# A change to a kernel

A Trainium2 kernel in Tile. Each change is traced through the code before it is run; then its result is given, and at the end why.

## The inputs

From the reference program:

~~~python
D_MODEL = 1024
BATCH = 1
SEQ = 1024
DEPTH = 2
HEAD_DIM = 64
DIFF_HEADS = D_MODEL // (4 * HEAD_DIM)
FOX_HEADS = D_MODEL // (2 * HEAD_DIM)
DIFF_QK = DIFF_HEADS * 2 * HEAD_DIM
DIFF_V = DIFF_HEADS * 2 * HEAD_DIM
FOX_QK = FOX_HEADS * HEAD_DIM
FOX_V = FOX_HEADS * HEAD_DIM
ATTN_IN_SPLIT = (DIFF_QK, DIFF_QK, DIFF_V, FOX_QK, FOX_QK, FOX_V, FOX_HEADS)
ATTN_IN_WIDTH = sum(ATTN_IN_SPLIT)
ATTN_OUT_WIDTH = DIFF_V + FOX_V
Q_BLOCK = 128
FORGET_BIAS_INIT = 3.0
RNN_BLOCK_W = 128
RNN_WIDTH = (4 * D_MODEL // 3) // RNN_BLOCK_W * RNN_BLOCK_W
RNN_BLOCKS = RNN_WIDTH // RNN_BLOCK_W
CONV_WIDTH = 4
RG_C = 8.0
D_FF = 4 * D_MODEL
PLE_DIM = 256
N_ATTN_LAYERS = (DEPTH + 1) // 2
N_REC_LAYERS = DEPTH // 2
NORM_EPS = 1e-6
SUBLN_EPS = 1e-5
kernel_name = "hybrid_diff_fox_rglru_block"
~~~

The reference program's inputs, by name, type and shape:

~~~text
x: float32 [1, 1024, 1024]
p: float32 [2, 1, 1024, 256]
ln_mix_pre: float32 [2, 1024]
ln_mix_post: float32 [2, 1024]
ln_mlp_pre: float32 [2, 1024]
ln_mlp_post: float32 [2, 1024]
mlp_w_up: float32 [2, 1024, 4096]
mlp_w_down: float32 [2, 4096, 1024]
ple_w_proj: float32 [2, 256, 1024]
ple_norm: float32 [2, 1024]
ple_w_gate: float32 [2, 1024, 1024]
attn_w_in: float32 [1, 1024, 3080]
attn_b_forget: float32 [1, 8]
attn_w_out: float32 [1, 1024, 1024]
diff_lambda_q1: float32 [1, 64]
diff_lambda_k1: float32 [1, 64]
diff_lambda_q2: float32 [1, 64]
diff_lambda_k2: float32 [1, 64]
diff_subln: float32 [1, 128]
rec_w_in: float32 [1, 1024, 2560]
rec_conv_w: float32 [1, 4, 1280]
rec_conv_b: float32 [1, 1280]
rec_wx: float32 [1, 10, 128, 128]
rec_bx: float32 [1, 1280]
rec_wa: float32 [1, 10, 128, 128]
rec_ba: float32 [1, 1280]
rec_a_param: float32 [1, 1280]
rec_w_out: float32 [1, 1280, 1024]
~~~

## The kernel

This version passes the check below.

~~~python
import math
from contextlib import ExitStack
import concourse.bass as bass
import concourse.tile as tile
from concourse import bass_utils, mybir
from concourse.masks import make_identity
from concourse._compat import with_exitstack
F32 = mybir.dt.float32
F32R = mybir.dt.float32r
BF16 = mybir.dt.bfloat16
AF = mybir.ActivationFunctionType
ALU = mybir.AluOpType
PSUM = bass.MemoryType.PSUM
DRAM = bass.MemoryType.DRAM
P = 128
S = 1024
D = 1024
NT = S // P
KB = D // P
HD = 64
DH = 4
FH = 8
PD = 256
FF = 4096
RW = 1280
RB = RW // P
EPS = 1e-6
SUB_EPS = 1e-5
LAM_INIT = 0.8 - 0.6 * math.exp(-0.3 * 0)
NEG = -1.0e30
BIG = 3.0e38
WE = 1056
LEAD = 6
NPRE = 4
NLEAD = 8
@with_exitstack
def tile_hybrid_trunk(
    ctx: ExitStack,
    tc: tile.TileContext,
    x, p, ln_mix_pre, ln_mix_post, ln_mlp_pre, ln_mlp_post, mlp_w_up, mlp_w_down,
    ple_w_proj, ple_norm, ple_w_gate, attn_w_in, attn_b_forget, attn_w_out,
    diff_lambda_q1, diff_lambda_k1, diff_lambda_q2, diff_lambda_k2, diff_subln,
    rec_w_in, rec_conv_w, rec_conv_b, rec_wx, rec_bx, rec_wa, rec_ba,
    rec_a_param, rec_w_out,
    out,
    stop_after=None,
):
    nc = tc.nc
    def f32(ap):
        return ap.bitcast(F32)
    const = ctx.enter_context(tc.tile_pool(name="const", bufs=1))
    dram = ctx.enter_context(tc.tile_pool(name="dram", bufs=1, space=DRAM))
    upool = ctx.enter_context(tc.tile_pool(name="upool", bufs=1))
    wpool = ctx.enter_context(tc.tile_pool(name="wpool", bufs=3))
    rpool = ctx.enter_context(tc.tile_pool(name="rpool", bufs=4))
    ps = ctx.enter_context(tc.tile_pool(name="ps", bufs=2, space=PSUM))
    ident = const.tile([P, P], F32, name="ident")
    make_identity(nc, ident)
    nhalf = const.tile([P, 1], F32, name="nhalf")
    nc.vector.memset(nhalf, -0.5)
    one1 = const.tile([P, 1], F32, name="one1")
    nc.vector.memset(one1, 1.0)
    def row_tile():
        return rpool.tile([P, D], F32, name="row")
    u_h = [upool.tile([P, KB, 512], F32R, name=f"uh{t}") for t in range(2)]
    u_l = [upool.tile([P, KB, 512], F32R, name=f"ul{t}") for t in range(2)]
    hD = [dram.tile([P, D], F32, name=f"hD{t}") for t in range(NT)]
    eD = [[dram.tile([P, D], F32, name=f"eD{l}_{t}") for t in range(NT)] for l in range(2)]
    def bank(tag):
        return ps.tile([P, 512], F32, name=tag, bufs=2 if tag == "tp" else 1)
    turn_ = [0]
    def any_bank():
        turn_[0] += 1
        return bank(("mm", "tp", "av", "tp")[turn_[0] % 4])
    def split(dst_h, dst_l, src):
        nc.scalar.copy(out=dst_h, in_=src)
        nc.vector.tensor_tensor(out=dst_l, in0=src, in1=f32(dst_h), op=ALU.subtract)
    class W:
        pass
    wslots = [(wpool, "wA", 3)] * 3
    wcount = [0]
    def stage(src, a, n):
        raw = wpool.tile([P, WE], F32, name="wraw", bufs=2)
        pool, tag, nb = wslots[wcount[0] % len(wslots)]
        wcount[0] += 1
        wh = pool.tile([P, WE], F32R, name=tag + "h", bufs=nb)
        wl = pool.tile([P, WE], F32R, name=tag + "l", bufs=nb)
        tot = a * n
        nc.sync.dma_start(out=raw[:, :tot].rearrange("p (a n) -> p a n", n=n), in_=src)
        split(wh[:, :tot], wl[:, :tot], raw[:, :tot])
        w = W()
        w.h = wh[:, :tot].rearrange("p (a n) -> p a n", n=n)
        w.l = wl[:, :tot].rearrange("p (a n) -> p a n", n=n)
        return w
    def stage_k(wap, k0, nk, c0, ncol):
        src = wap[k0 * P:(k0 + nk) * P, c0:c0 + ncol].rearrange("(k q) c -> q k c", q=P)
        return stage(src, nk, ncol)
    def stage_row(wap, r0):
        return stage_k(wap, r0, 1, 0, D)
    def mm3(dst, lh, ll, rh, rl, start, stop):
        nc.tensor.matmul(dst, lh, rh, start=start, stop=False)
        nc.tensor.matmul(dst, lh, rl, start=False, stop=False)
        nc.tensor.matmul(dst, ll, rh, start=False, stop=stop)
    def feat_group(dst, w, th):
        for kb in range(KB):
            mm3(dst, w.h[:, kb, :], w.l[:, kb, :], u_h[th][:, kb, :], u_l[th][:, kb, :],
                kb == 0, kb == KB - 1)
    def tok_group(dst, tb, pick, kbs=range(KB), lhs=None, start=True, stop=True):
        th, j = divmod(tb, 4)
        sl = slice(j * P, (j + 1) * P)
        for kb in kbs:
            if lhs is None:
                lh, ll = u_h[th][:, kb, sl], u_l[th][:, kb, sl]
            else:
                lh, ll = lhs(kb, th, sl)
            rh, rl = pick(kb)
            mm3(dst, lh, ll, rh, rl, start and kb == kbs[0], stop and kb == kbs[-1])
    def rms(small, junk, src, n=D, eps=EPS, scale=1.0):
        ss = small.tile([P, 1], F32, name="ss", bufs=4)
        nc.scalar.activation(out=junk, in_=src, func=AF.Square, scale=scale, accum_out=ss)
        ms = small.tile([P, 1], F32, name="ms", bufs=4)
        nc.gpsimd.tensor_scalar(out=ms, in0=ss, scalar1=1.0 / n, scalar2=eps,
                                op0=ALU.mult, op1=ALU.add)
        rs = small.tile([P, 1], F32, name="rs", bufs=4)
        nc.gpsimd.tensor_tensor(out=rs, in0=ms, in1=nhalf, op=ALU.pow)
        return rs
    def scale_gain(dst, src, rs, g):
        nc.vector.scalar_tensor_tensor(out=dst, in0=src, scalar=rs, in1=g,
                                       op0=ALU.mult, op1=ALU.mult)
    def to_u(tb, n):
        th, j = divmod(tb, 4)
        for hf in range(2):
            tp = any_bank()
            for q in range(4):
                kb = hf * 4 + q
                nc.tensor.transpose(tp[:, q * P:(q + 1) * P], n[:, kb * P:(kb + 1) * P], ident)
            dh = u_h[th][:, hf * 4:(hf + 1) * 4, j * P:(j + 1) * P]
            dl = u_l[th][:, hf * 4:(hf + 1) * 4, j * P:(j + 1) * P]
            split(dh, dl, tp.rearrange("p (k t) -> p k t", t=P))
    pend = []
    def to_u_later(tb, n):
        pend.append((tb, n))
    def need_u(tbs):
        todo = [q for q in pend if q[0] in tbs]
        pend[:] = [q for q in pend if q[0] not in tbs]
        for tb, n in todo:
            to_u(tb, n)
    def drain(keep):
        need_u([q[0] for q in pend[:max(0, len(pend) - keep)]])
    def bcast_row(dst, row):
        nc.sync.dma_start(out=dst, in_=row.broadcast_to(list(dst.shape)))
    def log_sigmoid(dst, z, work):
        shp = list(z.shape)
        def t(n):
            return work.tile(shp, F32, name=f"ls_{n}")
        az, e, d, t1, t2, acc = t("az"), t("e"), t("d"), t("t1"), t("t2"), t("acc")
        nc.vector.scalar_tensor_tensor(out=az, in0=z, scalar=-1.0, in1=z, op0=ALU.mult, op1=ALU.max)
        nc.scalar.activation(out=e, in_=az, func=AF.Exp, scale=-1.0)
        nc.vector.tensor_scalar(out=d, in0=e, scalar1=2.0, scalar2=None, op0=ALU.add)
        nc.vector.reciprocal(out=d, in_=d)
        nc.vector.tensor_tensor(out=t1, in0=e, in1=d, op=ALU.mult)
        nc.vector.tensor_tensor(out=t2, in0=t1, in1=t1, op=ALU.mult)
        nc.vector.memset(acc, 1.0 / 17.0)
        for k in range(15, 0, -2):
            nc.vector.tensor_tensor(out=acc, in0=acc, in1=t2, op=ALU.mult)
            nc.vector.tensor_scalar(out=acc, in0=acc, scalar1=1.0 / k, scalar2=None, op0=ALU.add)
        nc.vector.tensor_tensor(out=acc, in0=acc, in1=t1, op=ALU.mult)
        nc.vector.tensor_scalar(out=d, in0=z, scalar1=0.0, scalar2=None, op0=ALU.min)
        nc.vector.scalar_tensor_tensor(out=dst, in0=acc, scalar=-2.0, in1=d, op0=ALU.mult, op1=ALU.add)
    cols = const.tile([P, 81], F32, name="cols")
    lsp = const.tile([P, RB], F32, name="lsp")
    nlsp = const.tile([P, RB], F32, name="nlsp")
    bfg = const.tile([P, FH], F32, name="bfg")
    neglam = const.tile([P, 1], F32, name="neglam")
    CW, CB, BX, BA, AP_, SUB = 0, 40, 50, 60, 70, 80
    rows = const.tile([81, P], F32, name="rows")
    def load_small():
        nc.sync.dma_start(out=rows[0:40, :], in_=rec_conv_w[0].rearrange("j (n q) -> (j n) q", q=P))
        for off, ap in ((CB, rec_conv_b), (BX, rec_bx), (BA, rec_ba), (AP_, rec_a_param)):
            nc.sync.dma_start(out=rows[off:off + RB, :], in_=ap[0].rearrange("(n q) -> n q", q=P))
        nc.sync.dma_start(out=rows[80:81, :], in_=diff_subln)
    def setup_small(work):
        tp = bank("tp")
        nc.tensor.transpose(tp[:, 0:81], rows, ident[0:81, 0:81])
        nc.scalar.copy(out=cols, in_=tp[:, 0:81])
        log_sigmoid(lsp, cols[:, AP_:AP_ + RB], work)
        nc.vector.tensor_scalar(out=lsp, in0=lsp, scalar1=8.0, scalar2=None, op0=ALU.mult)
        nc.vector.tensor_scalar(out=nlsp, in0=lsp, scalar1=-1.0, scalar2=None, op0=ALU.mult)
        nc.vector.tensor_scalar(out=cols[:, SUB:SUB + 1], in0=cols[:, SUB:SUB + 1],
                                scalar1=1.0 - LAM_INIT, scalar2=None, op0=ALU.mult)
        tmp = work.tile([P, 512], F32, name="st", bufs=2)
        lv = tmp[:, 0:4 * HD].rearrange("p (a d) -> p a d", d=HD)
        for i, ap in enumerate((diff_lambda_q1, diff_lambda_k1, diff_lambda_q2, diff_lambda_k2)):
            bcast_row(lv[:, i, :], ap)
        pr = tmp[:, 256:256 + HD]
        ls = tmp[:, 384:386]
        for i in range(2):
            nc.vector.tensor_tensor_reduce(out=pr, in0=lv[:, 2 * i, :], in1=lv[:, 2 * i + 1, :],
                                           scale=1.0, scalar=0.0, op0=ALU.mult, op1=ALU.add,
                                           accum_out=ls[:, i:i + 1])
        nc.scalar.activation(out=ls, in_=ls, func=AF.Exp)
        nc.vector.tensor_tensor(out=neglam, in0=ls[:, 1:2], in1=ls[:, 0:1], op=ALU.subtract)
        nc.vector.tensor_scalar(out=neglam, in0=neglam, scalar1=-LAM_INIT, scalar2=None, op0=ALU.add)
    def ple_setup(layer, work, pt_tag=("pt", 2), ph_tag="pth_", pl_tag="ptl_", hl_bufs=2, own=None):
        wt, g_ = [], []
        def weights():
            if own is None:
                g_.append(wpool.tile([P, WE], F32, name="wraw", bufs=2)[:, 0:D])
            else:
                g_.append(work.tile([P, D], F32, name="gx", bufs=3))
            bcast_row(g_[0], ple_norm[layer:layer + 1, :])
            for r in range(2):
                if own is None:
                    w = stage_row(ple_w_proj[layer], r)
                    wt.append((w.h[:, 0, :], w.l[:, 0, :]))
                else:
                    wh, wl = own()
                    rw = wpool.tile([P, WE], F32, name="wraw", bufs=2)
                    nc.sync.dma_start(out=rw[:, 0:D], in_=ple_w_proj[layer, r * P:(r + 1) * P, :])
                    split(wh, wl, rw[:, 0:D])
                    wt.append((wh, wl))
        ready = {}
        def prep(tb):
            if not wt:
                weights()
            pt = work.tile([P, PD], F32, name=pt_tag[0], bufs=pt_tag[1])
            nc.sync.dma_start(out=pt, in_=p[layer, 0, tb * P:(tb + 1) * P, :])
            tp = bank("tp")
            for q in range(2):
                nc.tensor.transpose(tp[:, q * P:(q + 1) * P], pt[:, q * P:(q + 1) * P], ident)
            ph = work.tile([P, PD], F32R, name=ph_tag, bufs=hl_bufs)
            pl = work.tile([P, PD], F32R, name=pl_tag, bufs=hl_bufs)
            split(ph, pl, tp[:, 0:PD])
            ready[tb] = (ph, pl)
        def one(tb):
            if tb not in ready:
                prep(tb)
            ph, pl = ready.pop(tb)
            acc = ps.tile([P, D], F32, name="sc")
            for nh in range(2):
                cs = slice(nh * 512, (nh + 1) * 512)
                for k in range(2):
                    ks = slice(k * P, (k + 1) * P)
                    mm3(acc[:, cs], ph[:, ks], pl[:, ks], wt[k][0][:, cs], wt[k][1][:, cs],
                        k == 0, k == 1)
            e = row_tile()
            rs = rms(work, e, acc)
            scale_gain(e, acc, rs, g_[0])
            nc.sync.dma_start(out=eD[layer][tb], in_=e)
        return prep, one
    def mixer_attention(woD):
        qD = [dram.tile([P, S], F32, name=f"qD{b}") for b in range(8)]
        kD = [dram.tile([P, S], F32, name=f"kD{b}") for b in range(8)]
        vD = [dram.tile([S, 256], F32, name=f"vD{b}") for b in range(4)]
        oD = [dram.tile([P, S], F32, name=f"oD{b}") for b in range(8)]
        offs = [P * (q * (q + 1)) // 2 for q in range(NT + 1)]
        frD = dram.tile([FH, offs[NT]], F32, name="frD")
        w_in = attn_w_in[0]
        with ExitStack() as cx:
            at = cx.enter_context(tc.tile_pool(name="at", bufs=1))
            zt = at.tile([P, NT, FH], F32, name="zt")
            upfront = [True]
            def feat_tile(c0, dst, scale):
                ws = []
                def group(th):
                    if not ws:
                        ws.append(stage_k(w_in, 0, KB, c0, P))
                    acc = any_bank() if upfront[0] else bank("mm")
                    need_u(range(th * 4, th * 4 + 4))
                    feat_group(acc, ws[0], th)
                    st = at.tile([P, 512], F32, name="st", bufs=2)
                    nc.scalar.mul(out=st, in_=acc, mul=scale)
                    nc.sync.dma_start(out=dst[:, th * 512:(th + 1) * 512], in_=st)
                return [lambda th=th: group(th) for th in range(2)]
            def tok_chunk(c0, dst, extra=0, ws=None):
                n = 256 + extra
                ws = [] if ws is None else ws
                def group(tb):
                    if not ws:
                        ws.extend(stage_k(w_in, 4 * i, 4, c0, n) for i in range(2))
                    acc = any_bank() if upfront[0] else bank("mm")
                    need_u([tb])
                    tok_group(acc[:, 0:n], tb,
                              lambda kb: (ws[kb // 4].h[:, kb % 4, :], ws[kb // 4].l[:, kb % 4, :]))
                    st = at.tile([P, 512], F32, name="st", bufs=2)
                    nc.scalar.copy(out=st[:, 0:256], in_=acc[:, 0:256])
                    nc.sync.dma_start(out=dst[tb * P:(tb + 1) * P, :], in_=st[:, 0:256])
                    if extra:
                        nc.vector.tensor_tensor(out=zt[:, tb, :], in0=acc[:, 256:n], in1=bfg, op=ALU.add)
                return [lambda tb=tb: group(tb) for tb in range(NT)]
            def load_dup(src, m):
                d = row_tile()
                for hf in range(2):
                    nc.sync.dma_start(out=d[hf * HD:(hf + 1) * HD, :], in_=src[m * HD:(m + 1) * HD, :])
                return d
            def load_map(blk, m):
                kd = load_dup(kD[blk], m)
                kh = at.tile([P, S], F32R, name="kh", bufs=3)
                kl = at.tile([P, S], F32R, name="kl", bufs=3)
                nc.scalar.copy(out=kh, in_=kd)
                nc.gpsimd.tensor_tensor(out=kl, in0=kd, in1=f32(kh), op=ALU.subtract)
                qd = load_dup(qD[blk], m)
                qs = at.tile([P, S], F32R, name="qs", bufs=3)
                nc.scalar.copy(out=qs, in_=qd)
                nc.gpsimd.tensor_tensor(out=qs[HD:P, :], in0=qd[HD:P, :], in1=f32(qs[HD:P, :]),
                                        op=ALU.subtract)
                return kh, kl, qs
            def load_v(c, c0):
                vr = row_tile().rearrange("q (k e) -> q k e", e=P)
                nc.sync.dma_start(out=vr, in_=vD[c].rearrange("(k q) e -> q k e", q=P)[:, :, c0:c0 + P])
                return vr
            def softmax(mp, qb, bias):
                kh, kl, qs = mp
                w = (qb + 1) * P
                sps = ps.tile([P, D], F32, name="sc")
                ql = qs[:, qb * P:(qb + 1) * P]
                for c0 in range(0, w, 512):
                    c1 = min(w, c0 + 512)
                    nc.tensor.matmul(sps[:, c0:c1], ql, kh[:, c0:c1], start=True, stop=False)
                    nc.tensor.matmul(sps[:, c0:c1], ql, kl[:, c0:c1], start=False, stop=True)
                sn = at.tile([P, S], F32, name="sn", bufs=5)
                nm = at.tile([P, 1], F32, name="nm", bufs=4)
                nc.vector.tensor_tensor_reduce(out=sn[:, :w], in0=sps[:, :w], in1=bias, scale=-1.0,
                                               scalar=BIG, op0=ALU.add, op1=ALU.min, accum_out=nm)
                z = at.tile([P, 1], F32, name="z", bufs=4)
                nc.scalar.activation(out=sn[:, :w], in_=sn[:, :w], func=AF.Exp, scale=-1.0,
                                     bias=nm, accum_out=z)
                r = at.tile([P, 1], F32, name="r", bufs=4)
                nc.vector.reciprocal(out=r, in_=z)
                return sn, r, z
            def attend(g, prob, av, terms):
                def turn(i):
                    tp = bank("tp")
                    n = 512 if i < g else 384
                    blocks = [(2 * i, 0, 0), (2 * i, 1, 1), (2 * i + 1, 0, 2), (2 * i + 1, 1, 3)]
                    if i == g:
                        blocks = [(2 * i, 0, 0), (2 * i, 1, 1), (2 * i + 1, 1, 2)]
                    for kb, j, pos in blocks:
                        nc.tensor.transpose(tp[:, pos * P:(pos + 1) * P],
                                            prob[j][:, kb * P:(kb + 1) * P], ident)
                    th = at.tile([P, 512], F32R, name="pth", bufs=2)
                    tl = at.tile([P, 512], F32R, name="ptl", bufs=2)
                    split(th[:, :n], tl[:, :n], tp[:, :n])
                    return th, tl
                def product(i, pt):
                    for kk in range(2):
                        kb = 2 * i + kk
                        full = not (i == g and kk == 1)
                        rc = slice(kk * 256, kk * 256 + (256 if full else P))
                        oc = slice(0, 256) if full else slice(P, 256)
                        for t, (lh, which) in enumerate(terms):
                            nc.tensor.matmul(av[:, oc], lh[:, kb, :], pt[which][:, rc],
                                             start=(kb == 0 and t == 0),
                                             stop=(kb == 2 * g + 1 and t == len(terms) - 1))
                prev = turn(0)
                for i in range(1, g + 1):
                    cur = turn(i)
                    product(i - 1, prev)
                    prev = cur
                product(g, prev)
            class Diff:
                def __init__(self, h, direct):
                    self.h, self.direct, self.inv = h, direct, {}
                def load(self):
                    h = self.h
                    self.bias = at.tile([P, S], F32, name="bias", bufs=2)
                    slope = 2.0 ** (-8.0 * (h + 1) / DH)
                    nc.gpsimd.iota(self.bias, pattern=[[1, S]], base=-(S - P), channel_multiplier=-1,
                                   allow_small_or_imprecise_dtypes=True)
                    nc.vector.tensor_scalar(out=self.bias, in0=self.bias, scalar1=slope, scalar2=None,
                                            op0=ALU.mult)
                    nc.gpsimd.affine_select(out=self.bias, in_=self.bias, pattern=[[-1, S]],
                                            compare_op=ALU.is_ge, fill=NEG, base=S - P,
                                            channel_multiplier=1)
                    self.mp = [load_map(h, m) for m in range(2)]
                    vr = load_v(h // 2, (h % 2) * P)
                    self.vh = at.tile([P, NT, P], F32R, name="vh")
                    self.vl = at.tile([P, NT, P], F32R, name="vl")
                    split(self.vh, self.vl, vr)
                def scores(self, g):
                    prob = []
                    for j in range(2):
                        qb = 2 * g + j
                        w = (qb + 1) * P
                        b = self.bias[:, S - w:S]
                        p0, r0, z0 = softmax(self.mp[0], qb, b)
                        p1, r1, _ = softmax(self.mp[1], qb, b)
                        c1 = at.tile([P, 1], F32, name="c1", bufs=4)
                        nc.vector.scalar_tensor_tensor(out=c1, in0=r1, scalar=neglam, in1=z0,
                                                       op0=ALU.mult, op1=ALU.mult)
                        nc.vector.scalar_tensor_tensor(out=p0[:, :w], in0=p1[:, :w], scalar=c1,
                                                       in1=p0[:, :w], op0=ALU.mult, op1=ALU.add)
                        prob.append(p0)
                        r0s = at.tile([P, 1], F32, name="r0s", bufs=8)
                        nc.gpsimd.tensor_copy(out=r0s, in_=r0)
                        self.inv[qb] = r0s
                    return prob
                def values(self, g, prob):
                    h = self.h
                    av = bank("av")[:, 0:256]
                    attend(g, prob, av, [(self.vh, 0), (self.vh, 1), (self.vl, 0)])
                    o = at.tile([P, 256], F32, name="ot", bufs=2)
                    nc.scalar.copy(out=o, in_=av)
                    def norm():
                        tq = bank("tp")
                        for j in range(2):
                            nc.tensor.transpose(tq[:, j * P:(j + 1) * P], o[:, j * P:(j + 1) * P], ident)
                        oq = at.tile([P, 256], F32, name="oq", bufs=2)
                        for j in range(2):
                            js = slice(j * P, (j + 1) * P)
                            r0 = self.inv[2 * g + j]
                            rs = rms(at, oq[:, js], tq[:, js], n=P, eps=SUB_EPS, scale=r0)
                            nc.vector.tensor_scalar(out=oq[:, js], in0=tq[:, js], scalar1=rs, scalar2=r0,
                                                    op0=ALU.mult, op1=ALU.mult)
                        def back():
                            tb_ = bank("tp")
                            for j in range(2):
                                nc.tensor.transpose(tb_[:, j * P:(j + 1) * P], oq[:, j * P:(j + 1) * P], ident)
                            sub = cols[:, SUB:SUB + 1]
                            if self.direct:
                                th, cc = divmod(g, 2)
                                cs = slice(cc * 256, (cc + 1) * 256)
                                dh, dl = u_h[th][:, h, cs], u_l[th][:, h, cs]
                                nc.scalar.mul(out=dh, in_=tb_[:, 0:256], mul=sub)
                                nc.vector.scalar_tensor_tensor(out=dl, in0=tb_[:, 0:256], scalar=sub, in1=f32(dh),
                                                               op0=ALU.mult, op1=ALU.subtract)
                            else:
                                of = at.tile([P, 256], F32, name="of", bufs=2)
                                nc.scalar.mul(out=of, in_=tb_[:, 0:256], mul=sub)
                                nc.sync.dma_start(out=oD[h][:, g * 256:(g + 1) * 256], in_=of)
                        later.append(back)
                    later.append(norm)
            class Fox:
                def __init__(self, h):
                    self.h = h
                def load(self):
                    pr, s = divmod(self.h, 2)
                    self.pr, self.s = pr, s
                    self.mn, self.lw = ((slice(0, HD), slice(HD, P)) if s == 0 else
                                        (slice(HD, P), slice(0, HD)))
                    self.mp = load_map(4 + pr, s)
                    vr = load_v(2 + pr // 2, (pr % 2) * P)
                    self.vs = at.tile([P, NT, P], F32R, name="vh" if s == 0 else "vl")
                    split(self.vs[:, :, self.mn], self.vs[:, :, self.lw], vr[:, :, s * HD:(s + 1) * HD])
                def scores(self, g):
                    prob = []
                    for j in range(2):
                        qb = 2 * g + j
                        w = (qb + 1) * P
                        b = at.tile([P, S], F32, name="bias", bufs=2)
                        nc.sync.dma_start(out=b[:, :w],
                                          in_=frD[self.h:self.h + 1, offs[qb]:offs[qb] + w].broadcast_to([P, w]))
                        nc.gpsimd.affine_select(out=b[:, w - P:w], in_=b[:, w - P:w], pattern=[[-1, P]],
                                                compare_op=ALU.is_ge, fill=NEG, base=0,
                                                channel_multiplier=1)
                        pq, r, _ = softmax(self.mp, qb, b[:, :w])
                        nc.vector.tensor_scalar(out=pq[:, :w], in0=pq[:, :w], scalar1=r, scalar2=None,
                                                op0=ALU.mult)
                        prob.append(pq)
                    return prob
                def values(self, g, prob):
                    mn, lw = self.mn, self.lw
                    av = bank("av")[:, 0:256]
                    attend(g, prob, av, [(self.vs, 0), (self.vs, 1)])
                    tmp = at.tile([P, 256], F32, name="ot", bufs=2)
                    nc.scalar.copy(out=tmp[mn, :], in_=av[lw, :])
                    o = at.tile([P, 256], F32, name="of", bufs=2)
                    nc.vector.tensor_tensor(out=o[mn, :], in0=av[mn, :], in1=tmp[mn, :], op=ALU.add)
                    nc.sync.dma_start(out=oD[4 + self.pr][mn, g * 256:(g + 1) * 256], in_=o[mn, :])
            def forget_bias():
                lf = at.tile([P, NT, FH], F32, name="lf")
                log_sigmoid(lf, zt, at)
                fr = row_tile()
                tp = ps.tile([P, D], F32, name="sc")
                for tb in range(NT):
                    nc.tensor.transpose(tp[0:FH, tb * P:(tb + 1) * P], lf[:, tb, :], ident)
                nc.scalar.copy(out=fr[0:FH, :], in_=tp[0:FH, :])
                cum = row_tile()
                nc.vector.tensor_tensor_scan(out=cum[0:FH, :], data0=one1[0:FH, :].to_broadcast([FH, S]),
                                             data1=fr[0:FH, :], initial=0.0, op0=ALU.mult, op1=ALU.add)
                for qb in range(NT):
                    w = (qb + 1) * P
                    rel = at.tile([P, S], F32, name="sn", bufs=5)
                    nc.vector.tensor_scalar(out=rel[0:FH, :w], in0=cum[0:FH, :w], scalar1=-1.0,
                                            scalar2=cum[0:FH, qb * P:qb * P + 1], op0=ALU.mult, op1=ALU.add)
                    nc.sync.dma_start(out=frD[:, offs[qb]:offs[qb] + w], in_=rel[0:FH, :w])
            def reload(blks):
                for b in blks:
                    t = row_tile()
                    nc.sync.dma_start(out=t, in_=oD[b])
                    for th in range(2):
                        cs = slice(th * 512, (th + 1) * 512)
                        split(u_h[th][:, b, :], u_l[th][:, b, :], t[:, cs])
            def feats(blk):
                c = blk * P if blk < 4 else 1536 + (blk - 4) * P
                return feat_tile(c, qD[blk], HD ** -0.5), feat_tile(c + 512, kD[blk], 1.0)
            order = [6, 7, 4, 5, 0, 1, 2, 3]
            heads = {b: [Diff(b, b == 3)] if b < 4 else [Fox(2 * (b - 4) + s) for s in range(2)]
                     for b in order}
            vchunk = {6: (2816, 3, FH), 4: (2560, 2, 0), 0: (1024, 0, 0), 2: (1280, 1, 0)}
            def block_work(blk):
                q, k = feats(blk)
                w = q + k
                if blk in vchunk:
                    c0, i, ex = vchunk[blk]
                    w = w + tok_chunk(c0, vD[i], extra=ex)
                return w
            q, k = feats(6)
            c0, i, ex = vchunk[6]
            gain = at.tile([P, S], F32, name="bias", bufs=2)
            xts = {}
            def load_x(tb):
                xts[tb] = row_tile()
                nc.sync.dma_start(out=xts[tb], in_=x[0, tb * P:(tb + 1) * P, :])
            def norm_x(tb):
                n = at.tile([P, S], F32, name="sn", bufs=5)
                rs = rms(at, n, xts[tb])
                scale_gain(n, xts[tb], rs, gain)
                to_u_later(tb, n)
                if tb + 4 < NT:
                    load_x(tb + 4)
            load_x(0)
            bcast_row(gain, ln_mix_pre[0:1, :])
            load_x(1)
            wv = [stage_k(w_in, 4 * j, 4, c0, 256 + ex) for j in range(2)]
            load_x(2)
            bcast_row(bfg, attn_b_forget)
            load_x(3)
            v = tok_chunk(c0, vD[i], extra=ex, ws=wv)
            norm_x(0)
            norm_x(1)
            need_u([0])
            for tb in range(NT):
                if tb + 2 < NT:
                    norm_x(tb + 2)
                need_u([tb + 1])
                v[tb]()
            load_small()
            for f in [forget_bias] + q + k:
                f()
            upfront[0] = False
            _, ple = ple_setup(0, at, ("st", 2), "pth", "ptl", 2)
            def out_part():
                ws = {}
                def group(nh, tb):
                    if nh not in ws:
                        ws[nh] = [stage_k(attn_w_out[0], 4 + 2 * i, 2, nh * 512, 512) for i in range(2)]
                    acc = bank("mm")
                    tok_group(acc, tb, lambda kb: (ws[nh][(kb - 4) // 2].h[:, kb % 2, :],
                                                   ws[nh][(kb - 4) // 2].l[:, kb % 2, :]), range(4, KB))
                    st = at.tile([P, 512], F32, name="st", bufs=2)
                    nc.scalar.copy(out=st, in_=acc)
                    nc.sync.dma_start(out=woD[tb][:, nh * 512:(nh + 1) * 512], in_=st)
                return [lambda nh=nh, tb=tb: group(nh, tb) for nh in range(2) for tb in range(NT)]
            work_of = {b: block_work(order[n + 1]) if n + 1 < len(order) else
                       out_part() + [lambda tb=tb: ple(tb) for tb in range(NT)]
                       for n, b in enumerate(order)}
            work_of[2].append(lambda: reload((4, 5, 6, 7)))
            units = [(b, hd, g) for b in order for hd in heads[b] for g in ((3, 2, 1, 0) if b == 3 else range(4))]
            left = {b: len([1 for u in units if u[0] == b]) for b in order}
            later = []
            loaded = set()
            def ensure(hd):
                if id(hd) not in loaded:
                    loaded.add(id(hd))
                    hd.load()
            ensure(units[0][1])
            setup_small(at)
            probs = {0: units[0][1].scores(0)}
            for i, (blk, hd, g) in enumerate(units):
                work = work_of[blk]
                def fill(frac):
                    k = math.ceil(len(work) / max(1, left[blk] - 1) * frac)
                    for _ in range(min(k, len(work))):
                        work.pop(0)()
                if left[blk] == 1:
                    fill(1e9)
                if i + 1 < len(units):
                    _, nhd, ng = units[i + 1]
                    ensure(nhd)
                    probs[i + 1] = nhd.scores(ng)
                fill(0.5)
                run, later[:] = later[:], []
                for f in run:
                    f()
                hd.values(g, probs.pop(i))
                fill(1.0)
                left[blk] -= 1
                if blk == 3 and left[blk] == 2:
                    reload((0, 1, 2))
            for _ in range(2):
                run, later[:] = later[:], []
                for f in run:
                    f()
    def mixer_recurrent(hyD):
        w_in = rec_w_in[0]
        HALO = 3
        with ExitStack() as cx:
            rp = cx.enter_context(tc.tile_pool(name="rp", bufs=1))
            p1, g1 = ple_setup(1, rp, own=lambda: [rp.tile([P, S], F32R, name=t, bufs=2) for t in ("xh", "xl")])
            def col(off, n):
                return cols[:, off + n:off + n + 1]
            def special(**kw):
                ins = nc.scalar.activation(**kw)
                tc.stamp_issue_order_token(ins.ins, "rec_act")
            for c in range(RB // 2):
                blks = (2 * c, 2 * c + 1)
                final = c == RB // 2 - 1
                ys, xcs, xhs, gxs, gas, a_s = {}, {}, {}, {}, {}, {}
                wxr = {n: stage_k(w_in, 0, KB, RW + n * P, P) for n in blks}
                xrs = {n: rp.tile([P, HALO + S], F32, name="xr", bufs=2) for n in blks}
                order = [(n, th) for th in range(2) for n in blks] if c == 0 else \
                        [(n, th) for n in blks for th in range(2)]
                for n, th in order:
                    if th == 0:
                        nc.vector.memset(xrs[n][:, 0:HALO], 0.0)
                    if c == 0 and th == 1 and n == blks[0]:
                        for tb in range(NPRE):
                            g1(tb)
                    need_u(range(th * 4, th * 4 + 4))
                    acc = any_bank()
                    feat_group(acc, wxr[n], th)
                    nc.scalar.copy(out=xrs[n][:, HALO + th * 512:HALO + (th + 1) * 512], in_=acc)
                if c == 0:
                    for tb in range(NPRE, NT):
                        g1(tb)
                for n in blks:
                    xr = xrs[n]
                    xc = rp.tile([P, S], F32, name="xc", bufs=2)
                    nc.scalar.activation(out=xc, in_=xr[:, HALO:HALO + S], func=AF.Identity,
                                         scale=col(CW + 3 * RB, n), bias=col(CB, n))
                    for j in range(3):
                        nc.vector.scalar_tensor_tensor(out=xc, in0=xr[:, j:j + S], scalar=col(CW + j * RB, n),
                                                       in1=xc, op0=ALU.mult, op1=ALU.add)
                    xcs[n] = xc
                    xh = rp.tile([P, S], F32R, name="xh", bufs=2)
                    xl = rp.tile([P, S], F32R, name="xl", bufs=2)
                    split(xh, xl, xc)
                    xhs[n] = (xh, xl)
                def gate(n):
                    w = stage_k(w_in, 0, KB, n * P, P)
                    y = rp.tile([P, S], F32, name="y", bufs=3)
                    for th in range(2):
                        acc = any_bank()
                        feat_group(acc, w, th)
                        special(out=y[:, th * 512:(th + 1) * 512], in_=acc, func=AF.Gelu_apprx_tanh)
                    ys[n] = y
                def block_gates(n):
                    wg = rp.tile([P, 2 * P], F32, name="wg", bufs=2)
                    nc.sync.dma_start(out=wg[:, 0:P], in_=rec_wx[0, n])
                    nc.sync.dma_start(out=wg[:, P:2 * P], in_=rec_wa[0, n])
                    wgh = rp.tile([P, 2 * P], F32R, name="wgh", bufs=2)
                    wgl = rp.tile([P, 2 * P], F32R, name="wgl", bufs=2)
                    split(wgh, wgl, wg[:, 0:2 * P])
                    gx = rp.tile([P, S], F32, name="gx", bufs=3)
                    ga = rp.tile([P, S], F32, name="ga", bufs=2)
                    xh, xl = xhs[n]
                    for i, (dst, boff) in enumerate(((gx, BX), (ga, BA))):
                        acc = ps.tile([P, D], F32, name="sc")
                        ks = slice(i * P, (i + 1) * P)
                        for th in range(2):
                            cs = slice(th * 512, (th + 1) * 512)
                            mm3(acc[:, cs], wgh[:, ks], wgl[:, ks], xh[:, cs], xl[:, cs], True, True)
                        special(out=dst, in_=acc, func=AF.Sigmoid, bias=col(boff, n))
                    gxs[n], gas[n] = gx, ga
                if final:
                    block_gates(blks[0])
                    gate(blks[0])
                    gate(blks[1])
                    block_gates(blks[1])
                else:
                    later_gate = [blks[1]]
                    y0 = blks[0]
                    w0 = stage_k(w_in, 0, KB, y0 * P, P)
                    y = rp.tile([P, S], F32, name="y", bufs=3)
                    accs = []
                    for th in range(2):
                        acc = any_bank()
                        feat_group(acc, w0, th)
                        accs.append(acc)
                    block_gates(blks[0])
                    block_gates(blks[1])
                    for th in range(2):
                        special(out=y[:, th * 512:(th + 1) * 512], in_=accs[th], func=AF.Gelu_apprx_tanh)
                    ys[y0] = y
                    for n in later_gate:
                        gate(n)
                for n in blks:
                    a = rp.tile([P, S], F32, name="a", bufs=2)
                    special(out=a, in_=gas[n], func=AF.Exp, scale=lsp[:, n:n + 1])
                    special(out=gas[n], in_=gas[n], func=AF.Tanh, scale=nlsp[:, n:n + 1])
                    a_s[n] = a
                    m2 = rp.tile([P, S], F32, name="m2", bufs=1)
                    nc.scalar.activation(out=m2, in_=a, func=AF.Square)
                    nc.vector.scalar_tensor_tensor(out=gas[n], in0=m2, scalar=1.0, in1=gas[n],
                                                   op0=ALU.add, op1=ALU.mult)
                    nc.vector.tensor_tensor(out=gxs[n], in0=gxs[n], in1=xcs[n], op=ALU.mult)
                hss = {}
                for n in blks:
                    special(out=gas[n], in_=gas[n], func=AF.Sqrt)
                    nc.vector.memset(gas[n][:, 0:1], 1.0)
                    nc.vector.tensor_tensor(out=gxs[n], in0=gxs[n], in1=gas[n], op=ALU.mult)
                    hs = row_tile()
                    nc.vector.tensor_tensor_scan(out=hs, data0=a_s[n], data1=gxs[n], initial=0.0,
                                                 op0=ALU.mult, op1=ALU.add)
                    hss[n] = hs
                    if not final:
                        nc.vector.tensor_tensor(out=hs, in0=hs, in1=ys[n], op=ALU.mult)
                        nc.sync.dma_start(out=hyD[n], in_=hs)
                if final:
                    for n in blks:
                        nc.vector.tensor_tensor(out=hss[n], in0=hss[n], in1=ys[n], op=ALU.mult)
                        for th in range(2):
                            cs = slice(th * 512, (th + 1) * 512)
                            split(u_h[th][:, n - KB, :], u_l[th][:, n - KB, :], hss[n][:, cs])
            for n in range(RB - KB, KB):
                t = rp.tile([P, HALO + S], F32, name="xr", bufs=2)[:, 0:S]
                nc.sync.dma_start(out=t, in_=hyD[n])
                for th in range(2):
                    cs = slice(th * 512, (th + 1) * 512)
                    split(u_h[th][:, n, :], u_l[th][:, n, :], t[:, cs])
    class Main:
        def __init__(self, mp):
            self.mp = mp
            self.acc = [mp.tile([P, D], F32, name=f"acc{t}") for t in range(NT)]
            wslots.extend([(mp, "wB", 2)] * 2)
            wcount[0] = 0
        def gain(self, row):
            g = self.mp.tile([P, D], F32, name="gain", bufs=2)
            bcast_row(g, row)
            return g
        def hrow(self, src=None):
            t = row_tile()
            if src is not None:
                nc.sync.dma_start(out=t, in_=src)
            return t
        def post(self, tb, g, src):
            h = self.hrow(src)
            junk = self.mp.tile([P, 512], F32, name="r", bufs=2).bitcast(BF16)
            a = self.acc[tb]
            rs = rms(self.mp, junk, a)
            scale_gain(a, a, rs, g)
            nc.gpsimd.tensor_tensor(out=h, in0=h, in1=a, op=ALU.add)
            return h
        def pre(self, tb, g, h):
            a = self.acc[tb]
            rs = rms(self.mp, a, h)
            scale_gain(a, h, rs, g)
            to_u_later(tb, a)
        def tok_product(self, wap, kbs, evac, lhs=None, lead=0):
            for nh in range(2):
                w = {kb // 2: stage_k(wap, kb, 2, nh * 512, 512) for kb in kbs[::2]}
                def pick(kb):
                    return w[kb // 2].h[:, kb % 2, :], w[kb // 2].l[:, kb % 2, :]
                begun = {}
                if lead and nh == 0:
                    for tb in range(NLEAD):
                        if tb < 4:
                            begun[tb] = any_bank()
                        else:
                            if tb % 2 == 0:
                                pair = ps.tile([P, D], F32, name="sc")
                            begun[tb] = pair[:, (tb % 2) * 512:(tb % 2 + 1) * 512]
                        tok_group(begun[tb], tb, pick, kbs[:lead], lhs, stop=False)
                for tb in range(NT):
                    if tb in begun:
                        acc = begun[tb]
                        tok_group(acc, tb, pick, kbs[lead:], lhs, start=False)
                    else:
                        acc = any_bank()
                        if nh == 0:
                            need_u([tb])
                        tok_group(acc, tb, pick, kbs, lhs)
                    if nh == 1:
                        drain(1)
                    evac(tb, nh, acc)
        def mlp(self, layer, done, ths=(0, 1)):
            NSC = FF // 512
            for c in range(NSC):
                hid, ws = {}, {}
                order = [(fb, th) for fb in range(4) for th in range(2)]
                if c == 0:
                    order = [(fb, th) for th in ths for fb in range(4)]
                for fb, th in order:
                    if fb not in ws:
                        ws[fb] = stage_k(mlp_w_up[layer], 0, KB, c * 512 + fb * P, P)
                    if c == 0:
                        need_u(range(th * 4, th * 4 + 4))
                    acc = any_bank()
                    feat_group(acc, ws[fb], th)
                    r = self.mp.tile([P, 512], F32, name="r", bufs=2)
                    hh = self.mp.tile([P, 512], F32R, name="hh", bufs=8)
                    hl = self.mp.tile([P, 512], F32R, name="hl", bufs=8)
                    nc.scalar.activation(out=r, in_=acc, func=AF.Relu)
                    nc.scalar.activation(out=hh, in_=r, func=AF.Square)
                    nc.vector.tensor_tensor(out=acc, in0=r, in1=r, op=ALU.mult)
                    nc.vector.tensor_tensor(out=hl, in0=acc, in1=f32(hh), op=ALU.subtract)
                    hid[fb, th] = (hh, hl)
                wd = [stage_row(mlp_w_down[layer], c * 4 + k) for k in range(4)]
                for tb in range(NT):
                    th, j = divmod(tb, 4)
                    sl = slice(j * P, (j + 1) * P)
                    acc = ps.tile([P, D], F32, name="sc")
                    for nh in range(2):
                        cs = slice(nh * 512, (nh + 1) * 512)
                        for k in range(4):
                            hh, hl = hid[k, th]
                            mm3(acc[:, cs], hh[:, sl], hl[:, sl], wd[k].h[:, 0, cs], wd[k].l[:, 0, cs],
                                k == 0, k == 3)
                    if c == 0:
                        nc.vector.tensor_copy(out=self.acc[tb], in_=acc)
                    else:
                        nc.vector.tensor_tensor(out=self.acc[tb], in0=acc, in1=self.acc[tb], op=ALU.add)
                    if c == NSC - 1:
                        drain(1)
                        done(tb)
        def mlp_and_ple(self, layer, last, ths=(0, 1)):
            g1 = self.gain(ln_mlp_post[layer:layer + 1, :])
            def after_mlp(tb):
                h = self.post(tb, g1, hD[tb])
                nc.sync.dma_start(out=hD[tb], in_=h)
                to_u_later(tb, h)
            self.mlp(layer, after_mlp, ths)
            g2 = None if last else self.gain(ln_mix_pre[layer + 1:layer + 2, :])
            def gate(tb, nh, acc):
                cs = slice(nh * 512, (nh + 1) * 512)
                a = self.acc[tb]
                e = self.mp.tile([P, 512], F32, name="hh", bufs=8)
                h = self.mp.tile([P, 512], F32, name="hl", bufs=8)
                nc.sync.dma_start(out=e, in_=eD[layer][tb][:, cs])
                nc.sync.dma_start(out=h, in_=hD[tb][:, cs])
                sg = self.mp.tile([P, 512], F32, name="r", bufs=2)
                nc.scalar.activation(out=sg, in_=acc, func=AF.Sigmoid)
                nc.vector.tensor_tensor(out=e, in0=e, in1=sg, op=ALU.mult)
                nc.vector.tensor_tensor(out=a[:, cs], in0=h, in1=e, op=ALU.add)
                if last:
                    nc.sync.dma_start(out=out[0, tb * P:(tb + 1) * P, cs], in_=a[:, cs])
                elif nh == 1:
                    nc.sync.dma_start(out=hD[tb], in_=a)
                    n = self.hrow()
                    rs = rms(self.mp, n, a)
                    scale_gain(n, a, rs, g2)
                    to_u_later(tb, n)
            self.tok_product(ple_w_gate[layer], range(KB), gate)
        def mix_out_split(self, layer, wap, src, part):
            g1 = self.gain(ln_mix_post[layer:layer + 1, :])
            g2 = self.gain(ln_mlp_pre[layer:layer + 1, :])
            w = [[stage_k(wap, 2 * i, 2, nh * 512, 512) for i in range(2)] for nh in range(2)]
            for tb in (4, 5, 6, 7, 0, 1, 2, 3):
                for nh in range(2):
                    cs = slice(nh * 512, (nh + 1) * 512)
                    pt = self.mp.tile([P, 512], F32, name="hh", bufs=8)
                    nc.sync.dma_start(out=pt, in_=part[tb][:, cs])
                    acc = any_bank()
                    tok_group(acc, tb, lambda kb: (w[nh][kb // 2].h[:, kb % 2, :], w[nh][kb // 2].l[:, kb % 2, :]),
                              range(4))
                    nc.vector.tensor_tensor(out=self.acc[tb][:, cs], in0=acc, in1=pt, op=ALU.add)
                drain(2)
                h = self.post(tb, g1, src(tb))
                nc.sync.dma_start(out=hD[tb], in_=h)
                self.pre(tb, g2, h)
        def mix_out(self, layer, wap, kbs, src, lhs=None):
            g = []
            def after(tb, nh, acc):
                nc.scalar.copy(out=self.acc[tb][:, nh * 512:(nh + 1) * 512], in_=acc)
                if not g:
                    g.extend(self.gain(ln[layer:layer + 1, :]) for ln in (ln_mix_post, ln_mlp_pre))
                if nh == 1:
                    h = self.post(tb, g[0], src(tb))
                    nc.sync.dma_start(out=hD[tb], in_=h)
                    self.pre(tb, g[1], h)
            self.tok_product(wap, kbs, after, lhs=lhs, lead=LEAD)
    woD = [dram.tile([P, D], F32, name=f"woD{t}") for t in range(NT)]
    mixer_attention(woD)
    with tc.tile_pool(name="main0", bufs=1) as mp:
        m = Main(mp)
        m.mix_out_split(0, attn_w_out[0], lambda tb: x[0, tb * P:(tb + 1) * P, :], woD)
        m.mlp_and_ple(0, False, (1, 0))
        del wslots[3:]
    hyD = [dram.tile([P, S], F32, name=f"hyD{n}") for n in range(RB)]
    mixer_recurrent(hyD)
    with tc.tile_pool(name="main1", bufs=1) as mp:
        m = Main(mp)
        extra = {}
        def spilled(n, th):
            if (n, th) not in extra:
                t = m.hrow(hyD[n])
                for i in range(2):
                    hh = mp.tile([P, 512], F32R, name="hh", bufs=8)
                    hl = mp.tile([P, 512], F32R, name="hl", bufs=8)
                    split(hh, hl, t[:, i * 512:(i + 1) * 512])
                    extra[n, i] = (hh, hl)
            return extra[n, th]
        def lhs(kb, th, sl):
            if kb < RB - KB:
                return [t[:, sl] for t in spilled(kb, th)]
            return u_h[th][:, kb % KB, sl], u_l[th][:, kb % KB, sl]
        m.mix_out(1, rec_w_out[0], list(range(2, RB)) + [0, 1], lambda tb: hD[tb], lhs=lhs)
        m.mlp_and_ple(1, True)
_INS = ['x', 'p', 'ln_mix_pre', 'ln_mix_post', 'ln_mlp_pre', 'ln_mlp_post', 'mlp_w_up', 'mlp_w_down',
        'ple_w_proj', 'ple_norm', 'ple_w_gate', 'attn_w_in', 'attn_b_forget', 'attn_w_out',
        'diff_lambda_q1', 'diff_lambda_k1', 'diff_lambda_q2', 'diff_lambda_k2', 'diff_subln',
        'rec_w_in', 'rec_conv_w', 'rec_conv_b', 'rec_wx', 'rec_bx', 'rec_wa', 'rec_ba',
        'rec_a_param', 'rec_w_out']
_OUTS = [((1, 1024, 1024), 'float32')]
def kernel(**inputs):
    import numpy as _np
    import concourse.bacc as _bacc
    import concourse.tile as _tile
    from concourse import mybir as _mybir
    from concourse.bass_utils import run_bass_kernel_spmd as _run
    nc = _bacc.Bacc("TRN2", target_bir_lowering=False, num_devices=1)
    arrays, args = {}, []
    for name in _INS:
        a = _np.ascontiguousarray(inputs[name])
        arrays[f"in_{name}_dram"] = a
        args.append(nc.dram_tensor(f"in_{name}_dram", a.shape, _mybir.dt.from_np(a.dtype), kind="ExternalInput").ap())
    for i, (shape, dtype) in enumerate(_OUTS):
        dt = _mybir.dt.from_np(_np.dtype(dtype))
        args.append(nc.dram_tensor(f"out_{i}_dram", shape, dt, kind="ExternalOutput").ap())
    with _tile.TileContext(nc, schedule_with_timeline_sim=True) as tc:
        tile_hybrid_trunk(tc, *args)
    r = _run(nc, [arrays], core_ids=[0])
    got = tuple(r.results[0][f"out_{i}_dram"] for i in range(len(_OUTS)))
    return got[0]
~~~

## The check

Each version is built for the chip and then run in the instruction-level simulator with its race detector on. The run must end, and the outputs must be finite and agree with the reference within bounds. A version can fail by a data race, a semaphore race, a deadlock, NaN or inf, wrong values, a read of memory that it has not written, or a refusal by the build. The simulator fills memory that was never written with NaN and refuses most reads of bytes that still belong to an earlier tile. Tile gives a tile its slot at its first write; tiles of one tag take their slots in the order in which the code first writes them, while other ready work may be reordered; a deadlock over slots is found when the kernel is built.

## Change 1, to the kernel above

~~~diff
--- before.py
+++ after.py
@@ -553,7 +553,7 @@
                     nc.sync.dma_start(out=woD[tb][:, nh * 512:(nh + 1) * 512], in_=st)
                 return [lambda nh=nh, tb=tb: group(nh, tb) for nh in range(2) for tb in range(NT)]
             work_of = {b: block_work(order[n + 1]) if n + 1 < len(order) else
-                       out_part() + [lambda tb=tb: ple(tb) for tb in range(NT)]
+                       (lambda A, B: B[:4] + A[:8] + B[4:] + A[8:])(out_part(), [lambda tb=tb: ple(tb) for tb in range(NT)])
                        for n, b in enumerate(order)}
             work_of[2].append(lambda: reload((4, 5, 6, 7)))
             units = [(b, hd, g) for b in order for hd in heads[b] for g in ((3, 2, 1, 0) if b == 3 else range(4))]
~~~

### Trace

1. There is one hunk, in `work_of` for the last block of `order` (block 3). The list was `out_part()` (16 groups) followed by eight `ple(tb)` calls. It becomes `B[:4] + A[:8] + B[4:] + A[8:]`, that is ple 0-3, out groups nh=0 for tb 0-7, ple 4-7, out groups nh=1. Touched by the new order are, among others, the tags `wraw` (2 slots), `wAh`/`wAl` (3 each), `st` (2), `pth`/`ptl` (2), the banks `mm`, `tp`, `sc`, the row tiles, and DRAM `woD` and `eD`. No shape or index changes.

2. When the items run. Block 3 has one Diff head and four units, so `left` starts at 4. The first `fill(0.5)` takes ceil(24/3*0.5) = 4 items: ple 0-3. `fill(1.0)` then takes ceil(20/3) = 7: groups (0,0)-(0,6). In the second unit, ceil(13/2*0.5) = 4 gives group (0,7) and ple 4, 5, 6, then ceil(9/2) = 5 gives ple 7 and groups (1,0)-(1,3). The third unit takes 2 and 2, the last four groups. All 24 items run, so nothing is dropped.

3. Do the out groups still read loaded data? They read `u_h`/`u_l` blocks 4-7 through `range(4, KB)`. `work_of[2].append(lambda: reload((4, 5, 6, 7)))` is emptied by block 2's last `fill(1e9)`, before block 3's units. The write precedes the read as before, so this closes. The reads of `woD` and `eD` come after attention in either order.

4. `wraw`: `weights()` takes `wpool.tile([P, WE], F32, name="wraw", bufs=2)` for the gain `g_[0]` and keeps it until ple 7's `scale_gain`. Does one remaining slot suffice for staging? Each `raw` is released after its `split`. In `weights()` itself, two `stage_row` calls already follow the gain, so they reuse the other slot one after the other. The out staging can do the same as long as each split can complete, which turns on the next tag.

5. `wAh`/`wAl`: `wslots = [(wpool, "wA", 3)] * 3` is the whole list here, since `wB` is added only in `Main`. ple 0 finds `wt` empty and calls `stage_row(ple_w_proj[layer], r)` for r = 0, 1, which takes two slots. Both are read by `wt[k][0][:, cs]` in every ple through ple 7, so neither can be released before ple 7's matmuls.

6. Group (0,0) then runs `ws[nh] = [stage_k(attn_w_out[0], 4 + 2 * i, 2, nh * 512, 512) for i in range(2)]`. Its first tile takes slot three, once the earlier feature weights have left. Its second tile is the fourth live one. The first of the pair is read with kb 4, 5 by all eight nh=0 groups, the second with kb 6, 7. Group (0,0) cannot finish kb 6 without the second tile and so keeps the one `mm` bank that the other nh=0 groups need before they can read the first, so the first is not released either.

7. Can the scheduler break this by moving ple 4-7 ahead? ple 4 starts in `prep`, with `pt = work.tile([P, PD], F32, name=pt_tag[0], bufs=pt_tag[1])`. The call is `ple_setup(0, at, ("st", 2), "pth", "ptl", 2)`, so `pt` has tag `st` of pool `at`. Each out group also makes `st = at.tile([P, 512], F32, name="st", bufs=2)`, first written by `nc.scalar.copy(out=st, in_=acc)` after the full kb 4-7 product. First writes within a tag follow code order, so ple 4's `pt` must come after the `st` of groups (0,0)-(0,7).

8. The cycle is therefore: the second out weight tile waits for a `wA` slot; the slots of ple weights wait for ple 7; ple 4's `pt` waits for group (0,0)'s `st`; that waits for the kb 6, 7 products, which need the second out weight tile. No free ready work is in it.

9. Comparison with the old order: nh=0 held two slots, nh=1 took the third and then a slot released by nh=0, and the ple weights came after. At no point did two interleaved users need four slots at once. The new order does, because ple is split around the nh=0 groups.

10. Weighing: data order, indices and the `wraw` tag close. The `wA` shortage, four live tiles against three slots, does not depend on timing, and the `st` order blocks the only escape. The forecast is a deadlock over slots, found when the kernel is built, before any value is computed.

Verdict before the run: it deadlocks (chance of passing: 3 in 100).

### Result

The version deadlocked.

~~~text
DeadlockException: Deadlock detected!
Tile mm_6775 (needed by I-6776, InstMatmult from kernel.py::101) is waiting for a slot of tag 'mm' (without tag= or offset=, a tile's tag is its name) of pool 'ps' (bufs=1); all of that tag's slots are held by mm_6759.
Tile wraw_7132 (needed by I-7135, InstDMACopy from kernel.py::89) is waiting for a slot of tag 'wraw' (without tag= or offset=, a tile's tag is its name) of pool 'wpool' (bufs=2); all of that tag's slots are held by wraw_6523, wraw_6753.
Tile wAh_6754 (needed by I-6757, InstTensorCopy from kernel.py::76) is waiting for a slot of tag 'wAh' (without tag= or offset=, a tile's tag is its name) of pool 'wpool' (bufs=3); all of that tag's slots are held by wAh_6526, wAh_6532, wAh_6748.
If the tiles on a line above must be live at the same time, raise bufs= for their tag or give some of them another tag.
  line 921, in kernel: with _tile.TileContext(nc, schedule_with_timeline_sim=True) as tc:
~~~

## Trying a fix

Steps 5 to 8 found it: wAh_6754 is the fourth live tile, held out by wAh_6526, wAh_6532 (ple) and wAh_6748 (out). The repair must end the ple pair's life at ple 3; a second setup for ple 4-7 does so without another slot.

~~~diff
--- before.py
+++ after.py
@@ -540,5 +540,5 @@
                 f()
             upfront[0] = False
-            _, ple = ple_setup(0, at, ("st", 2), "pth", "ptl", 2)
+            ples = [ple_setup(0, at, ("st", 2), "pth", "ptl", 2)[1] for _ in range(2)]
             def out_part():
                 ws = {}
@@ -554,5 +554,5 @@
                 return [lambda nh=nh, tb=tb: group(nh, tb) for nh in range(2) for tb in range(NT)]
             work_of = {b: block_work(order[n + 1]) if n + 1 < len(order) else
-                       (lambda A, B: B[:4] + A[:8] + B[4:] + A[8:])(out_part(), [lambda tb=tb: ple(tb) for tb in range(NT)])
+                       (lambda A, B: B[:4] + A[:8] + B[4:] + A[8:])(out_part(), [lambda tb=tb: ples[tb // 4](tb) for tb in range(NT)])
                        for n, b in enumerate(order)}
             work_of[2].append(lambda: reload((4, 5, 6, 7)))
~~~

After ple 3 the first pair and its gain are free, so the nh=0 pair fits. The second ple pair takes the spare slot and one freed by group (0,7); nh=1 takes the other, then one after ple 7. The second gain holds one wraw, leaving one for staging. No tile or SBUF byte is added. The risk is a cycle in another tag shared with attention, such as st or pth, but each use there ends within its item. Chance of passing: 92 in 100.

The patched version passed the check.

The run confirms that the cycle is gone and the values agree; the patched version was not run on a chip. The patch cures the fault and keeps the new order, giving up only the single staging: two rows and the gain are loaded again. So "No tile or SBUF byte is added" is false of tiles: seven more are allocated, in existing slots: the gain, and a raw, a high and a low tile for each of two rows. The "must" in the try was also too strong: going back to the old order, with all out groups ahead of ple, cures it too.

## Why change 1 failed

A slot is freed only after its tile's last reader, and `wslots = [(wpool, "wA", 3)] * 3` gives all users of `stage_k` and `stage_row` three between them here. Before the change, code order protected these lines: all out groups came ahead of ple, so each pair of weights followed readers that needed nothing staged later.

On a chip. The build stops while the instructions are being ordered, so no program exists and nothing reaches a chip.

The trace in hindsight. The forecast was right. Steps 5 to 8 decided it. Step 2's counts recompute: 4, 7, 4, 5, 2 and 2 make 24. Step 3 names the wrong fill: `work_of[2]` holds four feature groups and the reload, and block 2's fills take 1, 2, 1 and 1 of these five items, so the reload runs in the `fill(1.0)` of block 2's second unit and the later `fill(1e9)` finds the list empty; its conclusion, that the reload precedes block 3's units, still holds. Step 7's link through `st` is not printed in the message; it follows from the code's order of first writes. Step 4's doubt about `wraw` is settled: that tag also appears, held by `wraw_6523`, likely the gain, and by `wraw_6753`, likely the second out weight's raw tile, whose split needs the missing `wA` slot.

To carry over. When work items sharing a weight tag are reordered, count the tiles live at once from each item's first staging to the last item that reads them, and compare with `bufs`. Splitting one user around another adds their tiles together if the split user keeps its tiles across the gap. A count above `bufs` deadlocks when the last reader of every held tile depends, directly or through the order of first writes, on the tile that has no slot.
